# Respacing the norm-scale steps across the first two FFN units, and deferring the first unit's gating until its scale row is complete

A Trainium2 kernel in Tile, reviewed for correctness before it was run.

## The reference

~~~python
import math
import jax, jax.numpy as jnp
from jax import lax
import numpy as np
D_MODEL = 1024
BATCH = 1
SEQ = 1024
DEPTH = 1
D_FF = 2816
FFN_RES = 0.5
GLA_HEADS = 4
GLA_DK = 128
GLA_DV = 256
GLA_RANK = 16
GLA_TAU = 16.0
DN_HEADS = 8
DN_DK = 128
DN_DV = 128
CONV_K = 4
CHUNK = 64
EPS = 1e-6
GLA_QK = GLA_HEADS * GLA_DK
GLA_V = GLA_HEADS * GLA_DV
DN_QK = DN_HEADS * DN_DK
DN_V = DN_HEADS * DN_DV
IN_SIZES = (GLA_QK, GLA_QK, GLA_V, GLA_V, GLA_RANK,
            DN_QK, DN_QK, DN_V, DN_V, DN_HEADS, DN_HEADS,
            D_MODEL, D_MODEL)
D_IN = sum(IN_SIZES)
kernel_name = "macaron_gla_gdn_gated_merge"
def rms_norm(x, w):
    xf = x.astype(jnp.float32)
    xf = xf * lax.rsqrt(jnp.mean(xf * xf, axis=-1, keepdims=True) + EPS)
    return xf.astype(x.dtype) * w
def head_rms_norm(o, w, heads):
    b, t, _ = o.shape
    oh = o.reshape(b, t, heads, -1)
    oh = oh * lax.rsqrt(jnp.mean(oh * oh, axis=-1, keepdims=True) + EPS) * w.astype(jnp.float32)
    return oh.reshape(b, t, -1)
def swiglu(h, w_gate, w_up, w_down):
    return (jax.nn.silu(h @ w_gate) * (h @ w_up)) @ w_down
def to_chunks(t, heads):
    b, T, _ = t.shape
    return t.reshape(b, T // CHUNK, CHUNK, heads, -1).transpose(0, 3, 1, 2, 4)
def scalar_chunks(t):
    b, T, h = t.shape
    return t.reshape(b, T // CHUNK, CHUNK, h).transpose(0, 3, 1, 2)
def from_chunks(t):
    b, h, n, c, d = t.shape
    return t.transpose(0, 2, 3, 1, 4).reshape(b, n * c, h * d)
def causal_depthwise_conv(x, w):
    c = x.shape[-1]
    return lax.conv_general_dilated(
        x, w[:, None, :], window_strides=(1,), padding=[(CONV_K - 1, 0)],
        dimension_numbers=("NWC", "WIO", "NWC"), feature_group_count=c)
def gla_attention(q, k, v, log_a):
    f32 = jnp.float32
    q = to_chunks(q.astype(f32), GLA_HEADS) * GLA_DK ** -0.5
    k = to_chunks(k.astype(f32), GLA_HEADS)
    v = to_chunks(v.astype(f32), GLA_HEADS)
    b = jnp.cumsum(to_chunks(log_a.astype(f32), GLA_HEADS), axis=3)
    b_last = b[:, :, :, -1:, :]
    causal = jnp.tril(jnp.ones((CHUNK, CHUNK), bool))
    q_in = q * jnp.exp(b)
    scores = jnp.einsum("bhnid,bhnjd->bhnij", q_in, k * jnp.exp(-b))
    scores = jnp.where(causal, scores, 0.0)
    o_intra = jnp.einsum("bhnij,bhnjv->bhniv", scores, v)
    k_state = k * jnp.exp(b_last - b)
    a_chunk = jnp.exp(b_last[:, :, :, 0, :])
    def step(S, xs):
        qc, kc, vc, ac = xs
        o = jnp.einsum("bhcd,bhdv->bhcv", qc, S)
        S = S * ac[..., None] + jnp.einsum("bhcd,bhcv->bhdv", kc, vc)
        return S, o
    bsz = q.shape[0]
    S0 = jnp.zeros((bsz, GLA_HEADS, GLA_DK, GLA_DV), f32)
    xs = (jnp.moveaxis(q_in, 2, 0), jnp.moveaxis(k_state, 2, 0),
          jnp.moveaxis(v, 2, 0), jnp.moveaxis(a_chunk, 2, 0))
    _, o_inter = lax.scan(step, S0, xs)
    return from_chunks(o_intra + jnp.moveaxis(o_inter, 0, 2))
def gated_delta_attention(q, k, v, g, beta):
    f32 = jnp.float32
    q = to_chunks(q.astype(f32), DN_HEADS)
    k = to_chunks(k.astype(f32), DN_HEADS)
    q = q * lax.rsqrt(jnp.sum(q * q, -1, keepdims=True) + EPS) * DN_DK ** -0.5
    k = k * lax.rsqrt(jnp.sum(k * k, -1, keepdims=True) + EPS)
    v = to_chunks(v.astype(f32), DN_HEADS)
    G = jnp.cumsum(scalar_chunks(g.astype(f32)), axis=-1)
    beta = scalar_chunks(beta.astype(f32))[..., None]
    causal = jnp.tril(jnp.ones((CHUNK, CHUNK), bool))
    strict = jnp.tril(jnp.ones((CHUNK, CHUNK), bool), k=-1)
    decay = jnp.exp(jnp.where(causal, G[..., :, None] - G[..., None, :], -jnp.inf))
    k_beta = k * beta
    kk = jnp.einsum("bhnid,bhnjd->bhnij", k_beta, k) * decay
    M = jnp.eye(CHUNK, dtype=f32) + jnp.where(strict, kk, 0.0)
    rhs = jnp.concatenate([v * beta, k_beta * jnp.exp(G)[..., None]], axis=-1)
    sol = lax.linalg.triangular_solve(M, rhs, left_side=True, lower=True, unit_diagonal=True)
    u, w = sol[..., :DN_DV], sol[..., DN_DV:]
    qk = jnp.einsum("bhnid,bhnjd->bhnij", q, k) * decay
    q_dec = q * jnp.exp(G)[..., None]
    G_last = G[..., -1:]
    k_state = k * jnp.exp(G_last - G)[..., None]
    g_chunk = jnp.exp(G_last[..., 0])
    def step(S, xs):
        qdc, qkc, uc, wc, kc, gc = xs
        v_new = uc - jnp.einsum("bhcd,bhdv->bhcv", wc, S)
        o = jnp.einsum("bhcd,bhdv->bhcv", qdc, S) + jnp.einsum("bhij,bhjv->bhiv", qkc, v_new)
        S = S * gc[..., None, None] + jnp.einsum("bhcd,bhcv->bhdv", kc, v_new)
        return S, o
    bsz = q.shape[0]
    S0 = jnp.zeros((bsz, DN_HEADS, DN_DK, DN_DV), f32)
    xs = tuple(jnp.moveaxis(t, 2, 0) for t in (q_dec, qk, u, w, k_state, g_chunk))
    _, o = lax.scan(step, S0, xs)
    return from_chunks(jnp.moveaxis(o, 0, 2))
def hybrid_mixer(h, w_in, w_gla_gate, b_gla_gate, conv_w, dn_a_log, dn_dt_bias,
                 gla_head_norm, dn_head_norm, w_out):
    proj = h @ w_in
    cuts = [int(c) for c in np.cumsum(IN_SIZES)[:-1]]
    (gq, gk, gv, gr, glr, dq, dk, dv, dgate, dbeta, da, merge_a, merge_b) = jnp.split(proj, cuts, axis=-1)
    log_a = jax.nn.log_sigmoid(glr @ w_gla_gate + b_gla_gate).astype(jnp.float32) / GLA_TAU
    o_a = gla_attention(gq, gk, gv, log_a)
    o_a = head_rms_norm(o_a, gla_head_norm, GLA_HEADS) * jax.nn.silu(gr)
    qkv = jax.nn.silu(causal_depthwise_conv(jnp.concatenate([dq, dk, dv], axis=-1), conv_w))
    dq, dk, dv = qkv[..., :DN_QK], qkv[..., DN_QK:2 * DN_QK], qkv[..., 2 * DN_QK:]
    g = -jnp.exp(dn_a_log.astype(jnp.float32)) * jax.nn.softplus((da + dn_dt_bias).astype(jnp.float32))
    beta = jax.nn.sigmoid(dbeta)
    o_b = gated_delta_attention(dq, dk, dv, g, beta)
    o_b = head_rms_norm(o_b, dn_head_norm, DN_HEADS) * jax.nn.silu(dgate)
    y = jax.nn.sigmoid(merge_a) * o_a + jax.nn.sigmoid(merge_b) * o_b
    return y.astype(h.dtype) @ w_out
def setup_inputs(seed: int = 0) -> dict:
    key = jax.random.key(seed)
    ks = jax.random.split(key, 24)
    L = DEPTH
    f32 = jnp.float32
    def dense(k, fan_in, shape):
        return jax.random.normal(k, shape, f32) * fan_in ** -0.5
    def gain(k, shape):
        return 1.0 + 0.02 * jax.random.normal(k, shape, f32)
    dt = jnp.exp(jax.random.uniform(ks[11], (L, DN_HEADS), f32, math.log(1e-3), math.log(1e-1)))
    return {
        "x": jax.random.normal(ks[0], (BATCH, SEQ, D_MODEL), f32),
        "ffn1_norm": gain(ks[1], (L, D_MODEL)),
        "ffn1_w_gate": dense(ks[2], D_MODEL, (L, D_MODEL, D_FF)),
        "ffn1_w_up": dense(ks[3], D_MODEL, (L, D_MODEL, D_FF)),
        "ffn1_w_down": dense(ks[4], D_FF, (L, D_FF, D_MODEL)),
        "mix_norm": gain(ks[5], (L, D_MODEL)),
        "w_in": dense(ks[6], D_MODEL, (L, D_MODEL, D_IN)),
        "w_gla_gate": dense(ks[7], GLA_RANK, (L, GLA_RANK, GLA_QK)),
        "b_gla_gate": 0.1 * jax.random.normal(ks[8], (L, GLA_QK), f32),
        "conv_w": dense(ks[9], CONV_K, (L, CONV_K, 2 * DN_QK + DN_V)),
        "dn_a_log": jnp.log(jax.random.uniform(ks[10], (L, DN_HEADS), f32, 1.0, 16.0)),
        "dn_dt_bias": dt + jnp.log(-jnp.expm1(-dt)),
        "gla_head_norm": gain(ks[12], (L, GLA_DV)),
        "dn_head_norm": gain(ks[13], (L, DN_DV)),
        "w_out": dense(ks[14], D_MODEL, (L, D_MODEL, D_MODEL)),
        "ffn2_norm": gain(ks[15], (L, D_MODEL)),
        "ffn2_w_gate": dense(ks[16], D_MODEL, (L, D_MODEL, D_FF)),
        "ffn2_w_up": dense(ks[17], D_MODEL, (L, D_MODEL, D_FF)),
        "ffn2_w_down": dense(ks[18], D_FF, (L, D_FF, D_MODEL)),
        "final_norm": gain(ks[19], (D_MODEL,)),
    }
def reference(x, ffn1_norm, ffn1_w_gate, ffn1_w_up, ffn1_w_down, mix_norm, w_in,
              w_gla_gate, b_gla_gate, conv_w, dn_a_log, dn_dt_bias, gla_head_norm,
              dn_head_norm, w_out, ffn2_norm, ffn2_w_gate, ffn2_w_up, ffn2_w_down,
              final_norm):
    h = x
    for layer in range(DEPTH):
        h = h + FFN_RES * swiglu(rms_norm(h, ffn1_norm[layer]), ffn1_w_gate[layer],
                                 ffn1_w_up[layer], ffn1_w_down[layer])
        h = h + hybrid_mixer(rms_norm(h, mix_norm[layer]), w_in[layer], w_gla_gate[layer],
                             b_gla_gate[layer], conv_w[layer], dn_a_log[layer], dn_dt_bias[layer],
                             gla_head_norm[layer], dn_head_norm[layer], w_out[layer])
        h = h + FFN_RES * swiglu(rms_norm(h, ffn2_norm[layer]), ffn2_w_gate[layer],
                                 ffn2_w_up[layer], ffn2_w_down[layer])
    return rms_norm(h, final_norm)
_drawn_inputs = setup_inputs
def setup_inputs(seed=0):
    import zlib
    import numpy as np
    out = dict(_drawn_inputs(seed))
    spreads = {}
    factors = {'ffn1_norm': 5.222,
     'mix_norm': 3.413,
     'b_gla_gate': 4.49,
     'gla_head_norm': 31.164,
     'dn_head_norm': 28.932,
     'ffn2_norm': 21.067,
     'final_norm': 8.042}
    for name, (base, spread) in spreads.items():
        noise = np.random.default_rng([zlib.crc32(name.encode()), seed]).standard_normal(out[name].shape)
        drawn = base * np.exp(spread * noise) if base else spread * noise
        out[name] = __import__('jax').numpy.asarray(drawn.astype(out[name].dtype))
    for name, factor in factors.items():
        out[name] = (out[name] * factor).astype(out[name].dtype)
    return out
~~~

## The kernel before

This version passed the check below.

Parts that the change does not touch are left out, as marked.

~~~python
from contextlib import ExitStack, nullcontext
import concourse.bass as bass
import concourse.tile as tile
from concourse import mybir
from concourse._compat import with_exitstack
F32 = mybir.dt.float32
F32R = mybir.dt.float32r
I32 = mybir.dt.int32
AF = mybir.ActivationFunctionType
ALU = mybir.AluOpType
PSUM = bass.MemoryType.PSUM
DRAM = bass.MemoryType.DRAM
P = 128
T = 1024
D = 1024
FF = 2816
KT = D // P
NF = FF // P
EPS = 1e-6
NEG = -1e30
NCH = T // P
QSQ = (EPS * P) ** 0.5
D0 = [18, 19]
DCH = [[20, 16, 21, 17], [0, 2, 1, 3], [4, 6, 5, 7], [8, 10, 9, 11]]
DTAIL = [12, 13, 14, 15]
HALVES = ((0, 512), (512, 512))
LO, HI = slice(0, 512), slice(512, 1024)
FIRST = ((0, 256), (256, 256), (512, 512))
LAST = ((0, 512), (512, 256), (768, 256))
OBLOCKS = [[0, 1, 2, 3], [4, 5, 6, 7]]
C_ID, C_ONE, C_TRI, C_MIN, C_N = 0, 128, 256, 384, 512
P_F1, P_MX, P_F2, P_FN, P_GN, P_DN, P_BG, P_CW, P_AL, P_DT, P_N = (
    0, 8, 16, 24, 32, 34, 35, 39, 135, 136, 137)
ORDER = (0, 2, 4, 6, 1, 3, 5, 7)
PLAIN = (0, 1, 3, 5, 7)
GATES = ((), (), (), (), (), (), (4, 5), (6, 7))
SMALL = 0
U_DK, U_DQ, U_DV, U_GK, U_GQ, U_GV, U_GR, U_MA, U_DG, U_MB = (
    1, 9, 17, 25, 29, 33, 41, 49, 57, 65)
N_UNITS = 73
# ... lines 41 to 58 left out
):
    nc = tc.nc
    const = ctx.enter_context(tc.tile_pool(name="const", bufs=1))
    dram = ctx.enter_context(tc.tile_pool(name="dram", bufs=1, space=DRAM))
    xn = ctx.enter_context(tc.tile_pool(name="xn", bufs=1))
    wp = ctx.enter_context(tc.tile_pool(name="wp", bufs=4))
    rp = ctx.enter_context(tc.tile_pool(name="rp", bufs=2, side="right"))
    nc.scalar.preload_act_table_set("sqrt_and_others")
    cs = const.tile([P, C_TRI], F32, name="cs")
    prw = const.tile([P, 160], F32, name="pr")
# ... lines 69 to 79 left out
    def divide(**bufs):
        stp.close()
        banks.update(bufs, pool=stp.enter_context(
            tc.tile_pool(name="pp", bufs=1, space=PSUM, reuse_waits="tile")))
    def psum(tag, n):
        return banks["pool"].tile([P, n], F32, name=tag, tag=tag, bufs=banks[tag])
# ... lines 86 to 90 left out
    def load_unit(src, keep=None, stage=None):
        res = []
        for hf in range(2):
            raw = stage() if stage else rp.tile([P, 512], F32, name="raw", tag="raw", bufs=2)
            nc.sync.dma_start(out=raw, in_=src[:, hf * 512:hf * 512 + 512])
            if keep is None:
                wh = wp.tile([P, 512], F32R, name="wh", tag="wh")
                wl = wp.tile([P, 512], F32R, name="wl", tag="wl")
            else:
                wh, wl = keep[:, 0, hf], keep[:, 1, hf]
            with tc.high_priority(offset=400):
                nc.scalar.copy(out=wh, in_=raw)
                nc.vector.tensor_sub(out=wl, in0=raw, in1=wh.bitcast(F32))
            res += [(wh[:, k * P:(k + 1) * P], wl[:, k * P:(k + 1) * P]) for k in range(4)]
        return res
    def split(src, hi, lo, eng=None):
        a = nc.scalar.copy(out=hi, in_=src)
        b = (eng or nc.vector).tensor_sub(out=lo, in0=src, in1=hi.bitcast(F32))
        return a.ins, b.ins
    def dense(ps, wcols, xs, m=P, segs=None, at=None, steps=None):
        n = len(wcols)
        groups = [[g] for g in segs] if segs else [HALVES]
        for group in groups:
            for i in range(n):
                (wh, wl), (xh, xl) = wcols[i], xs[i]
                for a, (w, x) in enumerate(((wh, xl), (wl, xh), (wh, xh))):
                    for s0, sn in group:
                        sl = slice(s0, s0 + sn)
                        mm = nc.tensor.matmul(out=ps[:m, sl], lhsT=w[:, :m], rhs=x[:, sl],
                                              start=(i == 0 and a == 0), stop=(i == n - 1 and a == 2))
                if at is not None and i in at:
                    advance(steps, mm.ins)
    def advance(steps, ins):
        try:
            steps.send(ins)
        except StopIteration:
            pass
    def dense_pair(items, xs, segs, pre=None, steps=None, ats=((4,), (2,)), when=0):
        for i, g in enumerate(segs):
            if pre:
                steps = pre(g) or steps
            for (ps, w, m), at in zip(items, ats):
                dense(ps, w, xs, m, (g,), at if steps and i == when else None, steps)
    def rsqrt_newton(pool, v, n, tag, bufs=None):
        y = pool.tile([P, n], F32, name=tag, tag=tag, bufs=bufs)
        t = pool.tile([P, n], F32, name=tag + "q", tag=tag + "q", bufs=bufs)
        nc.vector.tensor_scalar(out=t.bitcast(I32), in0=v.bitcast(I32), scalar1=1, scalar2=None,
                                op0=ALU.arith_shift_right)
        nc.vector.tensor_scalar(out=y.bitcast(I32), in0=t.bitcast(I32), scalar1=-1, scalar2=0x5f3759df,
                                op0=ALU.mult, op1=ALU.add)
        for _ in range(3):
            nc.vector.tensor_mul(out=t, in0=y, in1=y)
            nc.vector.scalar_tensor_tensor(out=t, in0=v, scalar=-0.5, in1=t, op0=ALU.mult, op1=ALU.mult)
            nc.vector.scalar_tensor_tensor(out=y, in0=t, scalar=1.5, in1=y, op0=ALU.add, op1=ALU.mult)
        return y
    def pinned(ins):
        return tc.issue_after(ins) if ins else nullcontext()
    def run(steps):
        while True:
            try:
                next(steps)
            except StopIteration as e:
                return e.value
    def rms_steps(h, seg, tp):
        s0, sn = seg
        sl, nb = slice(s0, s0 + sn), sn // P
        accs = []
        for k in range(KT):
            sq = tp("acc" if k < 2 else "sq")
            if k in (0,1):
                nc.gpsimd.tensor_mul(out=sq[:, :sn], in0=h[k][:, sl], in1=h[k][:, sl])
            else:
                nc.scalar.activation(out=sq[:, :sn], in_=h[k][:, sl], func=AF.Square)
            if k < 2:
                accs.append(sq)
            else:
                eng = nc.gpsimd if k in (4,) else nc.vector
                eng.tensor_add(out=accs[k % 2][:, :sn], in0=accs[k % 2][:, :sn], in1=sq[:, :sn])
# ... lines 169 to 190 left out
    def norm_steps(h, seg, wcol, res, tp, y=None):
        s0, sn = seg
        sl = slice(s0, s0 + sn)
        if y is None:
            y = yield from rms_steps(h, seg, tp)
        for k in range(KT):
            if s0 == 0:
                res.append(new_x(k))
            n = tp("nx")[:, :sn]
            nc.vector.scalar_tensor_tensor(out=n, in0=h[k][:, sl], scalar=pr[:, wcol + k:wcol + k + 1], in1=y,
                                           op0=ALU.mult, op1=ALU.mult)
            norm_end[:] = split(n, res[k][0][:, sl], res[k][1][:, sl], nc.gpsimd if k % 2 else nc.vector)[1:]
    def scale_split(h, k, seg, wcol, res):
        sl = slice(seg[0], seg[0] + seg[1])
        if seg[0] == 0:
            res.append(new_x(k))
        hi, lo = (t[:, sl] for t in res[k])
        w = pr[:, wcol + k:wcol + k + 1]
        nc.scalar.activation(out=hi, in_=h[k][:, sl], func=AF.Copy, scale=w)
        norm_end[:] = [nc.vector.scalar_tensor_tensor(out=lo, in0=h[k][:, sl], scalar=w, in1=hi.bitcast(F32),
                                                      op0=ALU.mult, op1=ALU.subtract).ins]
    def scale_steps(h, ysc, tp):
        def part(seg):
            y = yield from rms_steps(h, seg, tp)
            nc.scalar.copy(out=ysc[:, seg[0]:seg[0] + seg[1]], in_=y)
        parts = [part(g) for g in HALVES]
        for p in parts:
# ... lines 218 to 226 left out
    def new_x(k):
        return (xn.tile([P, T], F32R, name=f"xh{k}", tag=f"xh{k}"),
                xn.tile([P, T], F32R, name=f"xl{k}", tag=f"xl{k}"))
    def block_units(blocks):
        base, units = 0, []
        for b in blocks:
            nd = 8 // len(b)
            units.append([(base + i, i * nd, nd) for i in range(KT // nd)])
            base += KT // nd
        return units
    def accumulate(wd, units, acts, h, scale, seg=None, step=None, held=None):
        nb = len(acts)
        for i, (ui, d0, nd) in enumerate(units):
            w = held[i] if held else load_unit(wd[ui])
            for dd in range(nd):
                cols = [w[j * nd + dd] for j in range(nb)]
                hd = h[d0 + dd]
                ps = ptile()
                dense(ps, cols, acts, segs=seg and (seg,))
                sl = slice(seg[0], seg[0] + seg[1]) if seg else slice(0, T)
                with tc.high_priority(offset=600 if seg else 0):
# ... lines 248 to 251 left out
    def hold(wd, units, tp):
        return [load_unit(wd[ui], tp.tile([P, 2, 2, 512], F32R, name=n, tag=n))
                for (ui, _, _), n in zip(units, ("t3h", "t3l", "t4h", "t4l"))]
    def s_tile(tp):
        return tp.tile([P, T], F32, name="s", tag="s", bufs=2)
    def norm_space(tp):
        w = [t[:, i * 512:i * 512 + 512] for t in (s_tile(tp), s_tile(tp)) for i in range(2)]
        for n, b in (("sr", 2), ("wt", 2), ("c11", 1), ("c21", 1), ("c22", 1)):
            w += [tp.tile([P, 512], F32, name=n, tag=n, bufs=b) for _ in range(b)]
        slots = {"acc": w[:4], "sq": w[4:8], "nx": w[8:]}
        nv, ny = ([tp.tile([P, 8], F32, name=n, tag=n, bufs=2) for _ in range(2)] for n in ("nv", "ny"))
        slots.update(nv=[t[:, :4] for t in nv], nt=[t[:, 4:] for t in nv], ny=[t[:, :4] for t in ny])
        used = {}
        def get(name):
            i = used.get(name, 0)
            used[name] = i + 1
            return slots[name][i % len(slots[name])]
        return get
    recent = []
    def strassen_products(tp, xs, tmp, corner, raws, place=bank, pool_steps=3, tq=None):
        comb = {}
        def tile512(n):
            return tp.tile([P, 512], F32, name=n, tag=n)
        def sums_own():
            for c in ("t2", "t3", "t4"):
                comb[c] = [(tq or tp).tile([P, 4, 512], F32R, name=c + p, tag=c + p) for p in "hl"]
            for k in range(4):
                def join(out, r, sl, eng):
                    eng.tensor_add(out=out, in0=xs[r][0][:, sl].bitcast(F32), in1=xs[r][1][:, sl].bitcast(F32))
                    return out
                b12 = join(corner(), k, HI, nc.vector)
# ... lines 283 to 291 left out
        def sums_inplace(k, tile):
            eng = nc.gpsimd if k < pool_steps else nc.vector
            hi, lo = xs[k][0][:, HI], xs[k][1][:, HI]
            v = tile(eng)
            eng.tensor_add(out=v, in0=lo.bitcast(F32), in1=hi.bitcast(F32))
            for t in xs[k]:
                eng.tensor_sub(out=v, in0=v, in1=t[:, LO].bitcast(F32))
            split(v, hi, lo, eng)
        def strassen(u0, u1, out, mid=None, early=False, begin=(None, None), last_sb=False):
            srcs = ((u0, 0), (u0, 1), (u1, 0), (u1, 1))
            a11, a12, a21, a22 = raws()
            for t, (u, hf) in zip((a11, a12, a21, a22), srcs):
                nc.sync.dma_start(out=t, in_=u[:, hf * 512:hf * 512 + 512])
            def combine(o, a, b, op):
                with tc.high_priority(offset=400), tc.issue_after(norm_end[0]):
                    nc.gpsimd.tensor_tensor(out=o, in0=a, in1=b, op=op)
                return o
            def product(ps, w, xpart, first=False):
                wh = wp.tile([P, 512], F32R, name="wh", tag="wh")
                wl = wp.tile([P, 512], F32R, name="wl", tag="wl")
                with tc.high_priority(offset=400):
                    recent[:] = split(w, wh, wl)
                for k in range(4):
                    c = slice(k * P, k * P + P)
                    xh, xl = xpart(k)
                    for a, (p, q) in enumerate(((wh, xl), (wl, xh), (wh, xh))):
                        nc.tensor.matmul(out=ps, lhsT=p[:, c], rhs=q, start=(first and k == 0 and a == 0),
                                         stop=(k == 3 and a == 2), skip_group_check=not first)
            def keep(name, ps):
                t = tile512(name)
                with tc.high_priority(offset=400):
                    marks[0] = nc.scalar.copy(out=t, in_=ps).ins
                return t
            def add(t, ps):
                with tc.high_priority(offset=400):
                    marks[1] = nc.vector.tensor_add(out=t, in0=t, in1=ps).ins
                return t
            def part(r, sl):
                return lambda k: [t[:, sl] for t in xs[r + k]]
            def own(c):
                return lambda k: [t[:, k] for t in comb[c]]
# ... lines 333 to 338 left out
            q = place()
            product(q, a12, part(4, LO), True)
            if begin[1]:
                begin[1]()
            add(c11, q)
            out(0, LO, c11, q)
            s1 = combine(tmp(), a21, a22, ALU.add)
            combine(a21, a11, a21, ALU.subtract)
            combine(a11, s1, a11, ALU.subtract)
            combine(a12, a12, a11, ALU.subtract)
            if mid and early:
                mid(marks)
            product(y, a11, own("t2"))
            c21 = keep("c21", y)
            z = place()
            product(z, a21, own("t3"), True)
            c22 = keep("c22", z)
            if mid and not early:
                mid(marks)
            product(y, s1, part(0, HI))
            out(1, HI, add(c22, y), c22)
            product(z, a22, own("t4"))
            out(1, LO, add(c21, z), c21)
            product(y, a12, part(4, HI))
            if last_sb:
                out(0, HI, keep("c11", y), None)
            else:
                out(0, HI, y, tile512("c11"))
        return sums_own, sums_inplace, strassen
    def ffn(h, xs, wg, wu, wd, tq, tp, ysc, first, last, pre, steps, after):
        def act_tiles():
            return [tq.tile([P, T], F32R, name=n, tag=n, bufs=2) for n in ("ah", "al")]
        def gate_up(j):
            gps, ups = ptile(), ptile()
            if j == 0:
                dense_pair(((gps, load_unit(wg[j]), P), (ups, load_unit(wu[j], stage=stage), P)), xs, first, pre, steps,
                           ((4,), (1, 5)), len(first) - 1)
            else:
                dense(gps, load_unit(wg[j]), xs)
                dense(ups, load_unit(wu[j]), xs)
            a = s_tile(tp)
            if j == 0:
                b = tq.tile([P, T], F32, name="al", tag="al", bufs=2)
                with tc.high_priority(offset=400):
                    nc.scalar.copy(out=a, in_=gps)
                    nc.scalar.copy(out=b, in_=ups)
                gps, ups = a, b
            nc.vector.tensor_mul(out=a, in0=ysc, in1=gps)
            nc.scalar.activation(out=a, in_=a, func=AF.Silu)
            nc.vector.tensor_mul(out=a, in0=a, in1=ysc)
            done[:] = [nc.vector.tensor_mul(out=a, in0=a, in1=ups).ins]
            nc.sync.dma_start(out=a_d[j], in_=a)
        done = []
        a_d = dram.tile([NF, P, T], F32, name="a_d")
        def stage():
            return tp.tile([P, 512], F32, name="sr", tag="sr", bufs=2)
        def raws():
            return ([rp.tile([P, 512], F32, name="raw", tag="raw", bufs=2) for _ in range(2)] +
                    [stage() for _ in range(2)])
        def weight_sum():
            return tp.tile([P, 512], F32, name="wt", tag="wt", bufs=2)
        sums_own, sums_inplace, strassen = strassen_products(tp, xs, weight_sum, weight_sum, raws, pool_steps=2, tq=tq)
        def gate_up2(j):
            ss = [s_tile(tp), s_tile(tp)]
            def put_gate(i, sl, c, _):
                s, y = ss[i][:, sl], ysc[:, sl]
                with tc.high_priority(offset=400):
                    nc.vector.tensor_mul(out=s, in0=y, in1=c)
                    nc.scalar.activation(out=s, in_=s, func=AF.Silu)
                    nc.gpsimd.tensor_mul(out=s, in0=s, in1=y)
            strassen(wg[j], wg[j + 1], put_gate)
            hs = []
            def put_up(i, sl, c, _):
                s = ss[i][:, sl]
                with tc.high_priority(offset=400):
                    nc.vector.tensor_mul(out=s, in0=s, in1=c)
                    if j == D0[0]:
                        if not hs:
                            hs.extend(zip(act_tiles(), act_tiles()))
                        split(s, hs[0][i][:, sl], hs[1][i][:, sl])
            strassen(wu[j], wu[j + 1], put_up)
            if j < D0[0]:
                for i in (1, 0):
                    nc.sync.dma_start(out=a_d[j + i], in_=ss[i])
            return list(zip(*hs)) if hs else ss
        def part_steps(k, ss, ops):
            (b11, b12), (b21, b22) = ([t[:, LO], t[:, HI]] for t in ss)
            def keep(n, b):
                split(b, *(o[k] for o in ops[n]))
            def at(n):
                pins = ()
                for _ in range(n):
# ... lines 431 to 434 left out
                return stack
            with (yield from at(2)):
                keep("b22", b22)
                nc.gpsimd.tensor_sub(out=b22, in0=b22, in1=b12)
                nc.gpsimd.tensor_sub(out=b12, in0=b12, in1=b11)
            with (yield from at(2)):
                keep("b11", b11)
                keep("b21", b21)
            with (yield from at(1)):
                keep("t3", b22)
                nc.gpsimd.tensor_add(out=b11, in0=b22, in1=b11)
            with (yield from at(1)):
                keep("t1", b12)
                nc.gpsimd.tensor_sub(out=b21, in0=b21, in1=b11)
            with (yield from at(1)):
                keep("t2", b11)
            with (yield from at(1)):
                keep("t4", b21)
        def chunk_ops(c):
            names = ("b11", "b21", "t2", "t3", "t1", "t4", "b22")
            res = {}
            for i, n in enumerate(names):
                if c % 2:
                    res[n] = [[t[:, k] for k in range(2)] for t in
                              (xn.tile([P, 2, 512], F32R, name=f"x{p}{i}", tag=f"x{p}{i}") for p in "hl")]
                elif i < 6:
                    m = ("t2h", "t2l", "t3h", "t3l", "t4h", "t4l")[i]
                    t = tq.tile([P, 4, 512], F32R, name=m, tag=m)
                    res[n] = [[t[:, 2 * p + k] for k in range(2)] for p in range(2)]
                else:
                    res[n] = [[tp.tile([P, 512], F32R, name=m, tag=m, bufs=bf) for m, bf in q]
                              for q in ((("c11", 1), ("c21", 1)), (("c22", 1), ("wt", 2)))]
            return res
        def prepare(c, ops, first=None):
            parts = [first] if first else []
            for k in range(len(parts), 2):
                ss = [p.tile([P, T], F32, name=n, tag=n, bufs=2)
                      for p, n in (((tq, "ah"), (tq, "al")) if k and c else ((tp, "s"), (tp, "s")))]
                for i in range(2):
                    nc.sync.dma_start(out=ss[i], in_=a_d[DCH[c][2 * i + k]])
                parts.append(ss)
            for k in range(2):
                yield from part_steps(k, parts[k], ops)
        def down(u, ops, h0, h1, steps):
            r1 = rp.tile([P, 512], F32, name="raw", tag="raw", bufs=2)
            r2 = tp.tile([P, 512], F32, name="sr", tag="sr", bufs=2)
            for i, t in enumerate((r1, r2)):
                nc.sync.dma_start(out=t, in_=u[:, i * 512:i * 512 + 512])
            w = tp.tile([P, 512], F32, name="wt", tag="wt", bufs=2)
            A, B = slice(0, 256), slice(256, 512)
            def load(t, n=512):
                wh = wp.tile([P, 512], F32R, name="wh", tag="wh")
                wl = wp.tile([P, 512], F32R, name="wl", tag="wl")
# ... lines 488 to 491 left out
                return wh, wl
            def product(ps, w, half, op, first=False):
                for k in range(2):
                    c = slice(half * 256 + k * P, half * 256 + k * P + P)
                    oh, ol = op[0][k], op[1][k]
                    for a, (p, q) in enumerate(((w[0], ol), (w[1], oh), (w[0], oh))):
                        nc.tensor.matmul(out=ps, lhsT=p[:, c], rhs=q, start=(first and k == 0 and a == 0),
                                         stop=(k == 1 and a == 2), skip_group_check=not first)
            def put(hd, sl, ps):
                with tc.high_priority(offset=400):
# ... lines 502 to 505 left out
            with tc.high_priority(offset=400):
                nc.gpsimd.tensor_sub(out=w[:, B], in0=r1[:, A], in1=r2[:, A])
                nc.gpsimd.tensor_add(out=r2[:, A], in0=r2[:, A], in1=r2[:, B])
                nc.gpsimd.tensor_sub(out=w[:, A], in0=r2[:, A], in1=r1[:, A])
                sums = [nc.gpsimd.tensor_sub(out=r1[:, A], in0=r1[:, B], in1=w[:, A]).ins]
            y = bank()
            product(y, w1, 0, ops["b11"], True)
# ... lines 513 to 533 left out
        with tc.issue_after(done[0]):
            at = [tq.tile([P, T], F32, name="ah", tag="ah", bufs=2) for _ in range(2)]
            for i in range(4):
                sums_inplace(i, lambda eng: at[i % 2][:, (LO, HI)[i // 2]])
        for j in range(2, NF - 4, 2):
            gate_up2(j)
# ... lines 540 to 545 left out
        run(prep)
        for c in range(len(DCH)):
            prep = None
            if c + 1 < len(DCH):
                nops = chunk_ops(c + 1)
                prep = prepare(c + 1, nops)
# ... lines 552 to 559 left out
        for n in ("t2h", "t2l"):
            t = tq.tile([P, 4, 512], F32R, name=n, tag=n).rearrange("p (j a) t -> p j (a t)", j=2)
            kept.append([t[:, k] for k in range(2)])
        for i, j in enumerate(DTAIL):
            t = s_tile(tp)
            nc.sync.dma_start(out=t, in_=a_d[j])
            acts.append([x[i] for x in kept] if i < 2 else act_tiles())
            split(t, *acts[-1])
        tail = [(2 + 4 * len(DCH) + i, 2 * i, 2) for i in range(4)]
        prev = (tail, acts)
        sqrt_table()
# ... lines 571 to 575 left out
    h_d = dram.tile([P, KT, T], F32, name="h_d")
    y_d = dram.tile([KT, P, T], F32, name="y_d")
    def pool(st, name, bufs=1, **kw):
        return st.enter_context(tc.tile_pool(name=name, bufs=bufs, reuse_waits="tile", **kw))
    with ExitStack() as st:
# ... lines 581 to 583 left out
        ha = hp.tile([P, KT, T], F32, name="ha")
        h = [ha[:, k] for k in range(KT)]
        def load_x(seg):
            s0, sn = seg
            nc.sync.dma_start(out=ha[:, :, s0:s0 + sn], in_=xT[:, :, s0:s0 + sn].rearrange("k p t -> p k t"))
        load_x(FIRST[0])
        xs, xs2 = [], []
        ysc = tp.tile([P, T], F32, name="ysc", tag="ysc")
        ns = norm_space(tp)
        def begin1(seg):
            if seg[0]:
                load_x(seg)
            for k in range(KT):
                scale_split(h, k, seg, P_F1, xs)
            if seg == FIRST[-1]:
                steps = scale_steps(h, ysc, ns)
                next(steps)
                return steps
        start = []
        def between(seg, ns):
# ... lines 604 to 608 left out
            start.extend([ptile(), ptile()])
            dense_pair(((start[0], load_unit(win[SMALL]), 72), (start[1], load_unit(win[U_DK]), P)), xs2, HALVES,
                       steps=steps)
        ffn(h, xs, g1, u1, d1, tq, tp, ysc, FIRST, HALVES, begin1, None, between)
        with tc.high_priority(offset=-4000):
            for k in range(KT):
                nc.gpsimd.dma_start(out=h_d[:, k], in_=ha[:, k])
    with ExitStack() as st:
        with ExitStack() as stm:
            ys, h, tq = mixer(stm, st, tc, pool, start, xs2, load_unit, dense, ptile, bank, rsqrt_newton, split, new_x,
                           accumulate, block_units(OBLOCKS), dram, pr, ident, ones, cst, eye, wlr, win,
                           wout, y_d, h_d, sqrt_table, strassen_products, rp, psum, divide, recent, pinned, run)
        tp = pool(st, "t2")
        xs = []
        ns = norm_space(tp)
        units = block_units(OBLOCKS)[1]
        held = hold(wout, units, tq)
        ysc = tp.tile([P, T], F32, name="ysc", tag="ysc")
        for seg in HALVES:
            accumulate(wout, units, ys[4:], h, 1.0, seg, lambda k: scale_split(h, k, seg, P_F2, xs), held=held)
        steps = scale_steps(h, ysc, ns)
        next(steps)
        res = []
        def finish(seg, ns):
# ... lines 633 to 635 left out
            for k in range(KT):
                if s0 == 0:
                    res.append(xn.tile([P, T], F32, name=f"o{k}", tag=f"xh{k}"))
                o = res[k][:, sl]
                nc.vector.scalar_tensor_tensor(out=o, in0=h[k][:, sl], scalar=pr[:, P_FN + k:P_FN + k + 1],
                                               in1=y, op0=ALU.mult, op1=ALU.mult)
                (nc.sync if k % 2 else nc.scalar).dma_start(out=out[k, :, sl], in_=o)
        ffn(h, xs, g2, u2, d2, tq, tp, ysc, HALVES, LAST, None, steps, finish)
def mixer(st, sto, tc, pool, start, xs, load_unit, dense, ptile, bank, rsqrt_newton, split, new_x, accumulate,
          ounits, dram, pr, ident, ones, cst, eye, wlr, win, wout, y_d, h_d, sqrt_table, strassen_products, rp, psum, divide, recent, pinned, run):
# ... lines 646 to 654 left out
    def big(tag, bufs=None, shape=None):
        p = cur[0] if cur else me if tag in early else mb
        return p.tile(shape or [P, T], F32, name=tag, tag=tag, bufs=bufs)
    def project(u, at=None, steps=None):
        if u == U_DK:
            return start[1]
        ps = ptile()
        dense(ps, load_unit(win[u]), xs, at=at if steps else None, steps=steps)
        return ps
    def v3(t, n=NCH):
        return t.rearrange("p (n i) -> p n i", n=n)
    ph = mp.tile([P, 99], F32, name="ph")
# ... lines 667 to 676 left out
    def half():
        return sp.tile([P, 512], F32, name="h", tag="h", bufs=4)
    def q4(t):
        return t.rearrange("p (n i) -> p n i", n=4)
    def conv_silu(u, c0, put, at=None, steps=None):
        ps = project(u, at, steps)
        for hf in range(2):
            t0, t1 = hf * 512, hf * 512 + 512
# ... lines 685 to 741 left out
    def load_decay(i):
        h = ORDER[i]
        gbs[i] = big("gb", 3)
        nc.sync.dma_start(out=gbs[i], in_=g_d[h:h + 1, :].broadcast_to([P, T]))
    def delta_decay(i):
        h = ORDER[i]
# ... lines 748 to 750 left out
        db = sp.tile([P, NCH, 2], F32, name="db", tag="db", bufs=2)
        nc.vector.tensor_copy(out=db, in_=ngt[:, h, :].unsqueeze(2).broadcast_to([P, NCH, 2]))
        nc.vector.tensor_add(out=db[0:64, :, 1], in0=db[0:64, :, 1], in1=gla[0:64])
        kdec = sp.tile([P, NCH], F32, name="kdec", tag="kdec", bufs=2)
        nc.vector.tensor_add(out=kdec, in0=db[:, :, 1], in1=glb)
        nc.scalar.activation(out=kdec, in_=kdec, func=AF.Exp)
        gl = sp.tile([P, NCH], F32, name="glast", tag="glast", bufs=2)
# ... lines 758 to 767 left out
        gla_c = sp.tile([P, NCH], F32, name="glac", tag="glac", bufs=2)
# ... lines 769 to 773 left out
    def delta_prep(i, kq, kdec, em, res):
# ... lines 775 to 777 left out
        ssk = sp.tile([P, NCH], F32, name="ssk", tag="ssk", bufs=2)
        for b in range(2):
# ... lines 780 to 782 left out
            for n in range(4):
                c = b * 4 + n
                jk = sp.tile([P, P], F32, name="jk", tag="jk", bufs=1)
# ... lines 786 to 791 left out
        cj = sp.tile([P, NCH], F32, name="cj", tag="cj", bufs=2)
# ... lines 793 to 814 left out
        l_d = dram.tile([32, 32, 32], F32, name=f"l_d{h}")
        x_d = dram.tile([2, 32, 32, 32], F32, name=f"x_d{h}")
# ... lines 817 to 824 left out
        for j in range(31):
            r, m = 31 - j, min(j + 1, 8)
            tmp = mp.tile([P, 256], F32, name="itmp", tag="itmp", bufs=1)
# ... lines 828 to 848 left out
    def delta_v(i, kq, gb, rs, res, steps):
# ... lines 850 to 853 left out
        def put_v(hf, acc, sg):
            nc.vector.scalar_tensor_tensor(out=acc, in0=sg, scalar=1.0, in1=acc, op0=ALU.add, op1=ALU.mult)
            vs.append(acc)
        conv_silu(U_DV + h, (16 + h) * 4, put_v, (1,3,), steps)
        pin = yield
# ... lines 859 to 894 left out
    def delta_rec(kq, qsq, vt3, gl, kst, qk, cj, yi):
        kT, qT = kq[:, :, 0, :], kq[:, :, 1, :]
        yi3, kst3, qk3 = v3(yi), v3(kst), v3(qk)
        S = None
        oT = big("oT", 3)
        for b in range(2):
            qo = bank()
            for n in range(4):
                c = b * 4 + n
                rw = sp.tile([P, 256], F32, name="rw", tag="Sg", bufs=2)
                if S is None:
                    r = vt3[:, c, :]
                else:
# ... lines 908 to 915 left out
                oc = qo[:, n * P:(n + 1) * P]
                nc.tensor.matmul(out=oc, lhsT=w, rhs=qk3[:, c, :], start=True, stop=(S is None))
                if S is not None:
                    nc.tensor.matmul(out=oc, lhsT=S, rhs=qT[:, c, :], start=False, stop=True)
                if c < NCH - 1:
                    q = bank()
                    nc.tensor.matmul(out=q[:, :P], lhsT=kst3[:, c, :], rhs=w, start=True, stop=True)
                    s2 = sp.tile([P, P], F32, name="S", tag="S", bufs=2)
                    if S is None:
                        nc.vector.tensor_copy(out=s2, in_=q[:, :P])
                    else:
                        nc.vector.scalar_tensor_tensor(out=s2, in0=S, scalar=gl[:, c:c + 1], in1=q[:, :P],
                                                       op0=ALU.mult, op1=ALU.add)
                    S = s2
# ... lines 930 to 937 left out
    def gla_pre(h):
# ... lines 939 to 941 left out
        wl = sp.tile([96, P], F32, name="wl", tag="wl", bufs=1)
        wr = sp.tile([96, P], F32R, name="wr", tag="wr", bufs=1)
        nc.sync.dma_start(out=wl, in_=wlr[:, h * P:(h + 1) * P])
        nc.scalar.copy(out=wr, in_=wl)
        nc.vector.tensor_sub(out=wr[64:96], in0=wl[64:96], in1=wr[64:96].bitcast(F32))
# ... lines 947 to 957 left out
        bl = sp.tile([P, 2, NCH], F32, name="bl", tag="bl", bufs=2)
        nc.vector.tensor_copy(out=bl, in_=b4[:, :, :, 63].rearrange("p n a -> p a n"))
        f = sp.tile([P, NCH], F32, name="f", tag="f", bufs=2)
# ... lines 961 to 968 left out
        return la, kt, f
    def gla_in(h, pre, mid=None):
        vtok = big("vtok", 1, [P, NCH, 256])
        parts = []
        def put_v(i, sl, c, _):
            if len(parts) < 2:
                turn(i, sl, c)
            parts.append((i, sl, c))
        def turn(i, sl, c):
            q = bank()
# ... lines 979 to 985 left out
        def put_kq(i, sl, c, _):
            with tc.high_priority(offset=400):
                if i:
                    la = pre[0]
                    nc.vector.scalar_tensor_tensor(out=la[:, sl], in0=c, scalar=P ** -0.5, in1=la[:, sl],
                                                   op0=ALU.mult, op1=ALU.mult)
                else:
                    kt = pre[1]
                    nc.vector.tensor_mul(out=kt[:, sl], in0=kt[:, sl], in1=c)
        strassen(win[U_GV + 2 * h], win[U_GV + 2 * h + 1], put_v, mid, h == 0, last_sb=True)
        strassen(win[U_GK + h], win[U_GQ + h], put_kq, begin=(rest(1), rest(0)))
        return vtok
    def gla_rec(la, kt, f, vtok):
# ... lines 999 to 1001 left out
        S = None
        for b in range(2):
# ... lines 1004 to 1023 left out
            for n in range(4):
                c = b * 4 + n
                for a in range(2):
                    oc = qo[a][:, n * P:(n + 1) * P]
                    nc.tensor.matmul(out=oc, lhsT=vtok[:, c, a * P:(a + 1) * P], rhs=sc3[:, n, :],
                                     start=True, stop=(S is None))
                    if S is not None:
                        nc.tensor.matmul(out=oc, lhsT=S[:, a * P:(a + 1) * P], rhs=qt3[:, c, :],
                                         start=False, stop=True)
                if c < NCH - 1:
                    q = bank()
                    nc.tensor.matmul(out=q[:, :256], lhsT=kh3[:, n, :], rhs=vtok[:, c, :], start=True, stop=True)
                    s2 = sp.tile([P, 256], F32, name="Sg", tag="Sg", bufs=2)
                    if S is None:
                        nc.vector.tensor_copy(out=s2, in_=q[:, :256])
                    else:
                        nc.vector.scalar_tensor_tensor(out=s2, in0=S, scalar=f[:, c:c + 1], in1=q[:, :256],
                                                       op0=ALU.mult, op1=ALU.add)
                    S = s2
            cc = slice(b * 512, b * 512 + 512)
            sqs = []
            for a in range(2):
                sq = half()
                nc.scalar.activation(out=sq, in_=qo[a], func=AF.Square, scale=1.0 / 16)
                sqs.append(sq)
            nc.vector.scalar_tensor_tensor(out=sqs[0], in0=sqs[0], scalar=EPS / P, in1=sqs[1], op0=ALU.add, op1=ALU.add)
            fac = out_rms(sqs[0])
# ... lines 1051 to 1054 left out
    def gate_pair(us, um, o, mid=None, early=False, new=False):
        def put(i, sl, c, sg):
            with tc.high_priority(offset=400):
                nc.scalar.activation(out=sg, in_=c, func=AF.Tanh, scale=0.5)
                fresh = new and sl.start not in halves
                if fresh:
                    halves.add(sl.start)
# ... lines 1062 to 1074 left out
    lr_d = dram.tile([96, T], F32, name="lr_d")
# ... lines 1076 to 1082 left out
    for r in range(3):
        nc.sync.dma_start(out=lr_d[32 * r:32 * r + 32], in_=sm[0:32])
    gt = big("oT", 3)
    gtm = gt[64:72]
# ... lines 1087 to 1089 left out
    nea = mp.tile([P, 1], F32, name="nea")
# ... lines 1091 to 1099 left out
    g_d = dram.tile([8, T], F32, name="g_d")
    nc.sync.dma_start(out=g_d, in_=sm[64:72])
    masks = mp.tile([P, C_N - C_TRI], F32, name="masks")
    nc.scalar.dma_start(out=masks, in_=cst[:, C_TRI:])
    tri, minmask = masks[:, :P], masks[:, P:]
    beta = mp.tile([P, 8, NCH], F32, name="beta")
    ngt = mp.tile([P, 8, NCH], F32, name="ngt")
# ... lines 1107 to 1121 left out
    run(delta_prep(0, kq0, kdec, em, preps))
    kqs.append(delta_kq(1, 0))
    delta_kq(1, 1, kqs[1])
    delta_blocks(em, preps[0][0])
    nd = delta_decay(1)
    outs = []
    for i in range(8):
# ... lines 1129 to 1139 left out
        if i < 6:
            kqs.append(delta_kq(i + 2, 0, None, v))
        else:
            run(v)
# ... lines 1144 to 1147 left out
        if 0 < i < 5:
            nc.sync.dma_start(out=y_d[ORDER[i - 1]], in_=outs[i - 1])
        if i < 7:
            delta_blocks(em, preps[i + 1][0])
        else:
            stl.close()
            stl = ExitStack()
            mx = pool(stl, "mx")
        outs.append(delta_rec(kq, qsq, vt3, gl0, kst, qk, cj, yi))
        if i == 0:
            nc.vector.tensor_mul(out=outs[0], in0=outs[0], in1=g0)
# ... lines 1159 to 1164 left out
    sums_own, sums_inplace, strassen = strassen_products(
        mx, xs, lambda: rp.tile([P, 512], F32, name="raw", tag="raw", bufs=2),
        lambda: rp.tile([P, 512], F32, name="raw", tag="raw", bufs=2),
        lambda: [mx.tile([P, 512], F32, name="sr", tag="sr", bufs=4) for _ in range(4)],
# ... lines 1169 to 1183 left out
    lrs = cur[0].tile([P, T], F32R, name="lrs", tag="lrs")
# ... lines 1185 to 1222 left out
    for p, tag in ((cur[0], "vtok"), (mx, "t2h")):
        pair = p.tile([P, 2, T], F32, name=tag, tag=tag)
# ... lines 1225 to 1236 left out
    h = [hp.tile([P, T], F32, name=f"h{k}", tag=f"h{k}") for k in range(KT)]
# ... lines 1238 to 1263 left out
def kernel(**inputs):
# ... lines 1265 to 1295 left out
    ins = {
        "xT": np.ascontiguousarray(a["x"][0].T).reshape(KT, P, T),
        "cst": cst, "eye": eye, "par": par,
        "wlr": np.tile(np.concatenate([a["w_gla_gate"][0], np.zeros((16, 512), f4)]), (3, 1)),
# ... lines 1300 to 1305 left out
    for n, v in ins.items():
        arrays[f"in_{n}"] = v
        args.append(nc.dram_tensor(f"in_{n}", v.shape, mybir.dt.from_np(v.dtype), kind="ExternalInput").ap())
    args.append(nc.dram_tensor("out", (KT, P, T), F32, kind="ExternalOutput").ap())
# ... lines 1310 to 1315 left out
~~~

## The change

The row-scale computation (`scale_steps`: sums, Newton rsqrt, broadcast into `ysc`) is interleaved with the first gate/up matmuls, and TensorE can wait on it when its three stages sit close together. The change spreads the stages out. One goes early in the last gate segment of unit 0, one late in its up segment, and the last into the gate matmuls of unit 1. The scaling and SiLU of unit 0 become a closure that runs after that last stage, so they still see the complete `ysc`.

~~~diff
--- before.py
+++ after.py
@@ -124,12 +124,14 @@
         try:
             steps.send(ins)
         except StopIteration:
             pass
-    def dense_pair(items, xs, segs, pre=None, steps=None, ats=((4,), (2,)), when=0):
+    def dense_pair(items, xs, segs, pre=None, steps=None, ats=((4,), (2,)), when=0, later=None):
         for i, g in enumerate(segs):
             if pre:
                 steps = pre(g) or steps
+            if later is not None and i == when:
+                later.append(steps)
             for (ps, w, m), at in zip(items, ats):
                 dense(ps, w, xs, m, (g,), at if steps and i == when else None, steps)
     def rsqrt_newton(pool, v, n, tag, bufs=None):
         y = pool.tile([P, n], F32, name=tag, tag=tag, bufs=bufs)
@@ -371,25 +373,31 @@
         def gate_up(j):
             gps, ups = ptile(), ptile()
             if j == 0:
                 dense_pair(((gps, load_unit(wg[j]), P), (ups, load_unit(wu[j], stage=stage), P)), xs, first, pre, steps,
-                           ((4,), (1, 5)), len(first) - 1)
+                           ((2,), (6,)), len(first) - 1, later)
             else:
-                dense(gps, load_unit(wg[j]), xs)
+                dense(gps, load_unit(wg[j]), xs, at=(4,), steps=later[0])
+                later[1]()
                 dense(ups, load_unit(wu[j]), xs)
             a = s_tile(tp)
             if j == 0:
                 b = tq.tile([P, T], F32, name="al", tag="al", bufs=2)
                 with tc.high_priority(offset=400):
                     nc.scalar.copy(out=a, in_=gps)
                     nc.scalar.copy(out=b, in_=ups)
                 gps, ups = a, b
-            nc.vector.tensor_mul(out=a, in0=ysc, in1=gps)
-            nc.scalar.activation(out=a, in_=a, func=AF.Silu)
-            nc.vector.tensor_mul(out=a, in0=a, in1=ysc)
-            done[:] = [nc.vector.tensor_mul(out=a, in0=a, in1=ups).ins]
-            nc.sync.dma_start(out=a_d[j], in_=a)
-        done = []
+            def finish():
+                nc.vector.tensor_mul(out=a, in0=ysc, in1=gps)
+                nc.scalar.activation(out=a, in_=a, func=AF.Silu)
+                nc.vector.tensor_mul(out=a, in0=a, in1=ysc)
+                done[:] = [nc.vector.tensor_mul(out=a, in0=a, in1=ups).ins]
+                nc.sync.dma_start(out=a_d[j], in_=a)
+            if j == 0:
+                later.append(finish)
+            else:
+                finish()
+        done, later = [], []
         a_d = dram.tile([NF, P, T], F32, name="a_d")
         def stage():
             return tp.tile([P, 512], F32, name="sr", tag="sr", bufs=2)
         def raws():
~~~

## The check

The check is the build for the chip, then a run in the instruction-level simulator with its race detector on. The run must end, and the outputs must be finite and agree with the reference within bounds. The ways it can end:

A. it passes
B. a data race: two accesses to the same memory (SBUF, PSUM or DRAM) that nothing orders, a PSUM bank conflict among them
C. a semaphore race: a wait that different increments can meet, or an increment or clear that is not ordered with a wait and can change what the wait sees
D. deadlock or hang: instructions wait on each other for ever, whether the build finds the cycle, the simulator stops, or the run times out
E. NaN or inf turns up in an output or on the way
F. wrong values: finite, but they differ from the reference by more than the check allows
G. a read of memory that was never written or still holds another tile's data, or an access out of bounds
H. the build refuses the kernel: no space, an operand or instruction that the hardware rules do not allow, or a check of the builder such as low-precision accumulation
I. the chip stops the program with an error

## The review, before the run

**Number of generator steps.** `load_unit` returns 8 column pairs, so `i` runs 0..7 and index 6 is valid.
- Before, the marks `((4,), (1, 5))` on one segment gave three `advance` calls.
- Now `((2,), (6,))` gives two. `dense(gps, load_unit(wg[j]), xs, at=(4,), steps=later[0])` gives the third, because with `segs=None` there is one group and `i == 4` is met once.
- The generator is resumed three times, as before, so it reaches the same final `ysc` copy.

**Contents of `later`.** `dense_pair` appends once, at `i == when`, after `steps = pre(g) or steps`.
- In the first FFN, `when` is 2, and `begin1` returns the generator exactly for `FIRST[-1]`.
- In the second FFN, `when` is 1 and `steps` is passed in.
- `gate_up(0)` then appends `finish`, so `later[0]` is the generator and `later[1]` the closure. Each `ffn` call makes fresh lists.
- Units 2 to 17 go through `gate_up2` in the visible loop. Units 18 to 21 are also pair-handled, by `D0` and the `first` argument of `prepare`. So `gate_up` serves j = 0 and 1 only.

**Closure binding.** `finish` captures `a`, `gps`, `ups` and `j` of its own call. For j = 0, `gps, ups = a, b` runs before the closure is made, so it reads the SBUF copies and writes `a_d[0]`. `done` ends as unit 1's last multiply, which the later `tc.issue_after(done[0])` expects.

**`ysc` read after write.** The third resume, which writes the last part of `ysc`, is traced inside unit 1's gate `dense`. `later[1]()` is traced after it, so Tile records the dependency. Unit 1's own `finish()` comes later still. No `ysc` reader is traced before the last writer.

**`s` slots (2).** `norm_space` places `acc` in two `s` tiles. Part 0 takes the first two half-tiles, in s1, and part 1 takes the two in s2. Then come `a` of unit 0 and `a` of unit 1.
- Unit 0's `a` is first written by `nc.scalar.copy(out=a, in_=gps)`, now before the third resume in program order.
- It needs one slot free. Part 0's sums should be consumed by the first or second resume, so s1 frees without unit 1.
- Unit 1's `a` is allocated after `later[1]()`, so no third live tile appears.

**PSUM and the pin; least trusted.** The third stage is pinned behind a matmul into unit 1's `gps`.
- A cycle needs two things: that `gps` must wait for unit 0's `gps` to be copied out, and that copy must wait for an `s` slot only the third stage frees.
- A wide tile is 2 of the 8 banks. With three wide tiles and two single banks, unit 1's `gps` takes the third wide slot and waits for nothing.
- With two wide tiles, a cycle would still need the last stage to touch s1 as well as s2. The bank counts and the body of `rms_steps` are not shown, so some deadlock risk stays.

**Weights.** `wh`/`wl` have 4 slots: units `wg[0]` and `wu[0]` fill them, and `wg[1]` takes those freed after unit 0's last gate matmul. The pinned matmul does not depend on the third stage. The staging `sr` tiles are used as before.

**`b` (tag `al`, 2 slots).** It lives longer, but `gate_up(1)` allocates no `al`. Later users come after `finish`.

**DRAM `a_d`.** Unit 0's store moves later. Its reads, in `prepare` for the second chunk, come much later and are tracked.

**Numerics.** The arithmetic, operands and dtypes are the same; only the order of issue changes. There are no new shapes and no new instruction forms.

**Other callers.** `between` calls `dense_pair` without `later`, which defaults to `None`, so it is unchanged.

Chances: A 0.90, B 0.01, C 0.005, D 0.04, E 0.005, F 0.015, G 0.01, H 0.01, I 0.005.

Forecast: A

## The result

The version passed the check. It also gave the right result on a Trainium2 chip.

## An earlier try

An earlier version of this change read memory that it had not written, or went out of bounds:

~~~text
RuntimeError: Attempt to read data for sbuf tensor ysc_91 (id: 9) accessed memory that's partially uninitialized
~~~

From that version to this one:

~~~diff
--- before.py
+++ after.py
@@ -370,32 +370,38 @@
     def ffn(h, xs, wg, wu, wd, tq, tp, ysc, first, last, pre, steps, after):
         def act_tiles():
             return [tq.tile([P, T], F32R, name=n, tag=n, bufs=2) for n in ("ah", "al")]
         def gate_up(j):
             gps, ups = ptile(), ptile()
             if j == 0:
                 dense_pair(((gps, load_unit(wg[j]), P), (ups, load_unit(wu[j], stage=stage), P)), xs, first, pre, steps,
                            ((2,), (6,)), len(first) - 1, later)
             else:
-                dense(gps, load_unit(wg[j]), xs, at=(4,) if later else None, steps=later and later[0])
+                dense(gps, load_unit(wg[j]), xs, at=(4,), steps=later[0])
+                later[1]()
                 dense(ups, load_unit(wu[j]), xs)
             a = s_tile(tp)
             if j == 0:
                 b = tq.tile([P, T], F32, name="al", tag="al", bufs=2)
                 with tc.high_priority(offset=400):
                     nc.scalar.copy(out=a, in_=gps)
                     nc.scalar.copy(out=b, in_=ups)
                 gps, ups = a, b
-            nc.vector.tensor_mul(out=a, in0=ysc, in1=gps)
-            nc.scalar.activation(out=a, in_=a, func=AF.Silu)
-            nc.vector.tensor_mul(out=a, in0=a, in1=ysc)
-            done[:] = [nc.vector.tensor_mul(out=a, in0=a, in1=ups).ins]
-            nc.sync.dma_start(out=a_d[j], in_=a)
+            def finish():
+                nc.vector.tensor_mul(out=a, in0=ysc, in1=gps)
+                nc.scalar.activation(out=a, in_=a, func=AF.Silu)
+                nc.vector.tensor_mul(out=a, in0=a, in1=ysc)
+                done[:] = [nc.vector.tensor_mul(out=a, in0=a, in1=ups).ins]
+                nc.sync.dma_start(out=a_d[j], in_=a)
+            if j == 0:
+                later.append(finish)
+            else:
+                finish()
         done, later = [], []
         a_d = dram.tile([NF, P, T], F32, name="a_d")
         def stage():
             return tp.tile([P, 512], F32, name="sr", tag="sr", bufs=2)
         def raws():
             return ([rp.tile([P, 512], F32, name="raw", tag="raw", bufs=2) for _ in range(2)] +
                     [stage() for _ in range(2)])
         def weight_sum():
             return tp.tile([P, 512], F32, name="wt", tag="wt", bufs=2)
~~~

## Why

**The scale row `ysc`.** This is the place that decides, and the earlier try shows it. Both versions resume the scale generator twice in unit 0, at `((2,), (6,))`, and a third time inside unit 1's gate matmuls, at `at=(4,)`. In the earlier try, unit 0's `nc.vector.tensor_mul(out=a, in0=ysc, in1=gps)` still stood in `gate_up(0)`, so it was traced before the third resume.

Tile takes dependencies from the order in which the code issues accesses. A later write to `ysc` therefore could not be a producer for that multiply; it could only be ordered after it. The simulator stopped on `ysc_91`, "partially uninitialized". The word "partially" fits `HALVES`: one half of the row copied, the other not yet. The trace does not print which half.

The present version wraps the four operations and the store in `finish` and appends it for `j == 0`. It calls `later[1]()` on the line after the `dense` that holds the third resume. Every reader of `ysc` is now issued after its last writer, and Tile inserts the wait. That move, with the guards on `later` dropped, is the whole difference between the failing and the passing version. A call placed before unit 1's gate `dense` would bring the same order back (not run).

**The number of resumes.** The old marks `((4,), (1, 5))` gave three, and the new ones give one, one and one. `advance` swallows `StopIteration`, so a surplus resume would pass unnoticed. A missing one would leave the generator short of its last copy, with the same kind of failure (not run).

**What `later` holds.** The append in `dense_pair` comes after `steps = pre(g) or steps` and runs only at `i == when`. In the first FFN the generator does not exist until `begin1` returns it for `FIRST[-1]`. An append before that line would have stored `None`, and `advance` would have called `send` on it (not run). Index 0 is the generator and index 1 the closure, because `gate_up(0)` appends `finish` only after `dense_pair` has returned.

**What the closure sees.** `gps, ups = a, b` precedes the definition of `finish`, and each call of `gate_up` has its own variables. The deferred multiplies read the SBUF copies, so the two PSUM tiles of unit 0 need not live until the row is ready.

**Slots.** The two `s` tiles of `norm_space` hold the sums: `acc` is `w[:4]`, two halves per tile. Unit 0's `a` is first written by the scalar copy, which now precedes the third resume in code order. It can have a slot once the first `s` tile is released. Unit 1's `a` is created after `later[1]()`. The build and the run ended, so no cycle over slots or banks formed.

**Not settled.** The yields inside `rms_steps` and `scale_steps` and the bank counts of `ptile` are left out above. The exact release that lets unit 0's copy start is therefore inferred, and how near the schedule comes to a slot cycle is unknown. No timing is given, so nothing shows whether the wider spacing helped.

## On a chip

The version gave the right result on a Trainium2 chip, so the claim for the chip rests on a run there, not on the simulator alone. What a missing wait can do on the chip is shown by the stale reads between neighbouring VectorE instructions without a semaphore, which the Trainium skill's page "VectorE: DVE Perf Modes" reports as measured on trn2. This kernel relies on Tile's waits for such pairs.

## The review in hindsight

The forecast was right. The deciding step was the `ysc` paragraph: it traced the third resume to unit 1's gate `dense`, noted that "`later[1]()` is traced after it", and concluded that "No `ysc` reader is traced before the last writer." The earlier try failed at exactly this point, so the review examined the property that separates the two versions.

The count of resumes, old against new, was the second necessary step: moving the readers only helps if the generator still reaches its last copy.

The review named the PSUM and pin paragraph as least trusted and kept a small chance for a deadlock there. That was fair, since the bank counts and `rms_steps` are left out. The earlier try suggests that the order of issue around `ysc` was the more delicate place, although the printed lines were enough to close it. No real flaw is visible in the reasoning.

## What to carry to other kernels

When a change spreads a producer over more of the following work, list every reader of its result and compare issue order, not expected execution order. By its own tracking, Tile makes a reader wait only for writers issued before it. In the simulator, a reader issued too early can show up as an uninitialised read when the buffer is fresh, as with `ysc_91` here. When such readers move into a closure, check that its names still hold the intended buffers when it is called, that the call stands after the last writer, and that the tiles it keeps alive longer do not hold slots other work needs.
